# A change to a kernel

A Trainium2 kernel in raw Bass. Each change is traced through the code before it is run; then its result is given, and at the end why.

## The inputs

From the reference program:

~~~python
D_MODEL = 1024
BATCH = 1
SEQ = 512
DEPTH = 1
D_MIX = D_MODEL
HGRN_W = D_MIX // 2
CONV_W = D_MIX - HGRN_W
HGRN_HEADS = 4
HGRN_DV = HGRN_W // HGRN_HEADS
HGRN_DK = 128
HGRN_F = HGRN_HEADS * HGRN_DK
CONV_GROUPS = 8
CONV_K = 3
CHUNK = 64
MEM_LEN = 256
MEM_HEADS = 4
MEM_HD = D_MODEL // MEM_HEADS
D_FF = int(math.ceil(8 * D_MODEL / 3 / 256) * 256)
EPS = 1e-6
IN_COLS = 3 * HGRN_F // HGRN_F * 0 + HGRN_F + HGRN_F + HGRN_W + HGRN_W + 3 * CONV_W
MOBA_HEADS = 8
MOBA_HEAD_DIM = 64
MOBA_BLOCK = 256
MOBA_TOPK = 3
MOBA_Q_CHUNK = 16
MOBA_WIDTH = MOBA_HEADS * MOBA_HEAD_DIM
DIFF_HEADS = 4
DIFF_HEAD_DIM = 64
DIFF_Q_BLOCK = 128
DIFF_WIDTH = DIFF_HEADS * 2 * DIFF_HEAD_DIM
N_BRANCHES = 2
IN_COLS_2 = 3 * MOBA_WIDTH + 3 * DIFF_WIDTH + N_BRANCHES * D_MODEL
D_FF_2 = -(-8 * D_MODEL // (3 * 256)) * 256
NORM_EPS = 1e-6
SUBLN_EPS = 1e-5
ALIBI_MAX_BIAS = 8.0
NEG = -1e30
_drawn_inputs = setup_inputs
def setup_inputs(seed=0):
    out = dict(first_inputs(seed))
    for name, value in second_inputs(seed + 1).items():
        if name != "x":
            out[name + "_2"] = value
    return out
def setup_inputs(seed=0):
    import zlib
    import numpy as np
    out = dict(_drawn_inputs(seed))
    spreads = {}
    factors = {'ffn1_norm': 3.141,
     'lb_param': 8.0,
     'hgrn_out_norm': 5.346,
     'xattn_norm': 8.0,
     'mem_norm': 8.0,
     'ffn2_norm': 5.593,
     'lam_q1_2': 4.186,
     'lam_k1_2': 3.546}
    for name, (base, spread) in spreads.items():
        noise = np.random.default_rng([zlib.crc32(name.encode()), seed]).standard_normal(out[name].shape)
        drawn = base * np.exp(spread * noise) if base else spread * noise
        out[name] = __import__('jax').numpy.asarray(drawn.astype(out[name].dtype))
    for name, factor in factors.items():
        out[name] = (out[name] * factor).astype(out[name].dtype)
    return out
~~~

## The kernel

This version passes the check below. Parts that the changes do not touch are left out, as marked.

~~~python
import math
from contextlib import ExitStack
import concourse.bass as bass
from concourse import mybir
F32 = mybir.dt.float32
F32R = mybir.dt.float32r
I32 = mybir.dt.int32
ACT = mybir.ActivationFunctionType
ALU = mybir.AluOpType
AX_X = mybir.AxisListType.X
P = 128
T = 512
# ... lines 13 to 36 left out
FFN_UNITS = GATE_UNITS + DOWN_UNITS
MIX1_UNITS, SQUARE_UNITS, MIX2_UNITS, BRANCH_UNITS = 14, 4, 20, 4
ATT_ORDER = (("q", 0), ("q", 1), ("v", 0), ("v", 1), ("q", 2), ("q", 3), ("v", 2), ("v", 3))
ATT_UNITS = len(ATT_ORDER)
U_FFN1 = 0
U_MIX1 = U_FFN1 + FFN_UNITS
# ... lines 43 to 47 left out
U_MIX2 = U_FFN2 + FFN_UNITS
U_BRANCH = U_MIX2 + MIX2_UNITS
# ... lines 50 to 54 left out
MIX2_COLS = [256 * j for j in (0, 2, 1, 3, 4, 5, 6, 8, 7, 9)] + [256 * j for j in range(10, MIX2_UNITS)]
X_LOAD, X_FFN1, X_MIX1, X_ATT, X_FFN2, X_FINAL, X_MIX2 = range(7)
N_FFN1, N_MIX1, N_ATT, N_FFN2, N_MIX2, N_FFN3 = range(6)
S_FFN1, S_MIX1, S_ATT, S_FFN2, S_FINAL, S_POST2, S_FFN3 = range(7)
STREAMS = [(0 if g == S_FFN1 else 2 if g == S_FINAL else 1) for g in range(7)]
SUMS_BEFORE = [sum(STREAMS[:g]) for g in range(7)]
R_FFN1, R_MIX1, R_ATT, R_FFN2, R_FINAL, R_MIX2, R_POST2, R_FFN3 = range(8)
def square_count(g, c, w=0):
    return C * (SUMS_BEFORE[g] + w) + c + 1
def summed_count(g, w=0):
    return SUMS_BEFORE[g] + w + 1 + (g > S_FFN1)
# ... lines 66 to 71 left out
def two_blocks(nc, a, out):
    with ExitStack() as ctx:
# ... lines 74 to 94 left out
        tmp = [sb(f"tmp{s}", [P, T], F32) for s in range(2)]
# ... lines 96 to 99 left out
        sumsq = sb("sum_squares", [P, T], F32)
        rstd = sb("rstd", [P, T], F32)
# ... lines 102 to 110 left out
        KB = 1024
# ... lines 112 to 148 left out
        ga = at("gate_a", [P, C, T], F32, arena)
# ... lines 150 to 157 left out
        gb = at("gate_b", [P, C, T], F32, arena + 48 * KB)
# ... lines 159 to 176 left out
        bank = [ctx.enter_context(nc.psum_tensor(f"bank{b}", [P, 512], F32)) for b in range(8)]
        w_loaded = [sem("w_loaded0"), sem("w_loaded1")]
        w_hi_ready, w_lo_ready = sem("w_hi_ready"), sem("w_lo_ready")
        unit_done = sem("unit_done")
# ... lines 181 to 191 left out
        sq_ready, sq_added, sq_summed = sem("sq_ready"), sem("sq_added"), sem("sq_summed")
        ln_done, rstd_ready, final_steps = sem("ln_done"), sem("rstd_ready"), sem("final_steps")
# ... lines 194 to 215 left out
        m2_act, m2_dve, m2_tanh = sem("m2_act"), sem("m2_dve"), sem("m2_tanh")
# ... lines 217 to 238 left out
        def m2_emptied(v):
            if v in (4, 5, 10, 11):
                return m2_act, 4 * (v - 3 if v < 6 else v - 7)
            return m2_dve, 2 * (v + 1 - 2 * (v > 5) - 2 * (v > 11))
        def y1_order(v):
            order = {14: (4, 5, 6), 15: (7, 0), 16: (1, 2), 17: (3,)}.get(v, ())
            first = {14: 0, 15: 3, 16: 5, 17: 7}.get(v, 0)
            return [(first + n, c) for n, c in enumerate(order)]
        @block.sync
        def _(sp):
# ... lines 249 to 259 left out
            def load_pair(m):
                c, rows = (m % 8) // 2, slice(64 * (m % 2), 64 * (m % 2) + 64)
                sp.wait_ge(m2_dve, 4 + 4 * (c // 2) + (8 if m >= 8 else 0))
# ... lines 263 to 306 left out
            load_ffn(U_FFN1, a["ffn1_gate"][0], a["ffn1_up"][0], a["ffn1_down"][0])
            for j, c0 in enumerate(MIX1_COLS):
                load_square(U_MIX1 + j, a["w_in"][0], 0, c0)
                if j == 1:
                    sp.wait_ge(unit_done, U_MIX1)
# ... lines 312 to 324 left out
            for j, c0 in enumerate(MIX2_COLS):
                load_square(U_MIX2 + j, a["w_in_2"][0], 0, c0)
                if j == 1:
                    sp.wait_ge(unit_done, U_MIX2)
# ... lines 329 to 332 left out
            for j in range(BRANCH_UNITS):
# ... lines 334 to 337 left out
                if MIX2_UNITS + j - 5 < MAPS:
                    load_pair(MIX2_UNITS + j - 5)
# ... lines 340 to 343 left out
            sp.wait_ge(unit_done, U_FFN3 + GATE_UNITS)
# ... lines 345 to 351 left out
        def _(pool):
# ... lines 353 to 358 left out
            def add_squares(g, chunks=range(1, C)):
                for c in chunks:
# ... lines 361 to 364 left out
                    pool.tensor_tensor(sumsq[:, :], sumsq[:, :], sq[n % 2][:, :], ALU.add).then_inc(sq_added, 1)
# ... lines 366 to 381 left out
            for i in range(TT):
                pool.wait_ge(first_sq, i + 1)
                pool.tensor_scalar(sumsq[:, i * P:(i + 1) * P], ident[:, :], small[:, XSQ + i:XSQ + i + 1], None,
# ... lines 385 to 393 left out
            for g in (S_ATT, S_FFN2, S_FINAL):
                add_squares(g)
            pool.wait_ge(unit_done, U_MIX2)
# ... lines 397 to 407 left out
            pool.wait_ge(rstd_ready, R_POST2 + 1)
            for c in range(1, C, 2):
                if c > 1:
                    pool.wait_ge(x_ready, C * X_MIX2 + c - 1)
                pool.tensor_tensor(tmp[1][:, :], ypost[:, c, :], rstd[:, :], ALU.mult).then_inc(scaled_pool, 1)
# ... lines 413 to 416 left out
        def _(pe):
# ... lines 418 to 423 left out
            def dense_released(u, pair, xh, xl):
                unit_split(u)
                s = u % 2
                for m in range(2):
                    for k in range(C):
# ... lines 429 to 431 left out
                        if k == C - 1 or m:
                            mm.then_inc(unit_done if m and k == C - 1 else n_used, 1)
            def dense(u, pair, xh, xl, wait_x=None, width=T, hooks=None, order=range(C), released=0):
                unit_split(u)
                s = u % 2
                for n, k in enumerate(order):
# ... lines 438 to 443 left out
                    if n == C - 1:
                        mm.then_inc(unit_done, 1)
                    elif n < released:
# ... lines 447 to 449 left out
            def dense_tokens(u, pair, xh, xl, tiles, hooks=None):
# ... lines 451 to 453 left out
                for i in range(tiles):
                    acc = bank[pair + i // per][:, (i % per) * 256:(i % per) * 256 + 256]
                    for k in range(C):
# ... lines 457 to 461 left out
                        if i == tiles - 1 and k == C - 1:
                            mm.then_inc(unit_done, 1)
                        if hooks and k % 2 and (2 * i + k // 4) in hooks and k % 4 == 3:
                            hooks[2 * i + k // 4]()
            def sum_over_partitions(g, b=7, w=0):
                if g == S_FFN1:
                    pe.wait_ge(first_diag, TT)
                else:
                    pe.wait_ge(sq_added, add_count(g, C - 1, w))
                pe.matmul(bank[b][:, :], ones[:, :], (sumsq, rstd)[w][:, :], start=True, stop=True).then_inc(sq_summed, 1)
            def turn_rstd(b):
                for i in range(TT):
                    mm = pe.matmul(bank[b][:, i:i + 1], rstd[:, i * P:(i + 1) * P], ident[:, 0:1], start=True, stop=True)
# ... lines 475 to 483 left out
            def ffn_products(f, base, index, sums, tokens=False):
                h0 = FC * f
                def gate_up(u, j, par, jj, first, hooks=None):
# ... lines 487 to 489 left out
                    for k in range(C):
# ... lines 491 to 496 left out
                        if k == C - 1:
                            mm.then_inc(unit_done, 1)
                        if hooks and k in hooks:
                            hooks[k]()
                def turn_middle():
                    pe.wait_ge(rstd_ready, R_FFN3 + 1)
# ... lines 503 to 507 left out
                if f == 0:
# ... lines 509 to 516 left out
                        if k == 2:
                            turn_in(1)
                    mm.then_inc(unit_done, 1)
                    pe.wait_ge(gains_loaded, 16 * (len(GAIN_ROWS) - 1))
                    pe.wait_ge(x_ready, 3)
                    pe.transpose(bank[6][:, 0:GAINS], gain_rows[:, :], ident[0:GAINS, 0:GAINS]).then_inc(gains_t, 1)
                else:
                    gate_up(base, 0, base % 2, 0, True)
                if f == 0:
                    pe.wait_ge(x_ready, 6)
                if tokens:
# ... lines 528 to 534 stand in the diff
                def chunk(n):
                    if isinstance(n, int):
                        return hhi[:, n, :], hlo[:, n, :]
                    return (hhi[:, bass.ds(n, 1), :].rearrange("p o t -> p (o t)"),
                            hlo[:, bass.ds(n, 1), :].rearrange("p o t -> p (o t)"))
                def down(u, n, par, first=False, last=False):
                    pe.wait_ge(w_lo_ready, u + 1)
                    pe.wait_ge(h_ready, 2 * n + (h0 + 2))
                    for d in ([4, 5, 6, 7, 0, 1, 2, 3] if first else range(C)):
                        if first and d == 0:
                            pe.wait_ge(gu_scaled, 2 * (h0 + FC))
# ... lines 546 to 552 left out
                    mm.then_inc(unit_done, 1)
                def down_tokens(u, n, par, first=False, last=False):
# ... lines 555 to 572 left out
                    mm.then_inc(unit_done, 1)
# ... lines 574 to 585 left out
            def warm(n):
                for _ in range(n):
                    pe.matmul(bank[0][:, 0:P], ones[:, :], ident[:, :], start=True, stop=True)
            def turn_in(half):
                for i in range(TT):
                    pe.wait_ge(x_loaded[half][i], 16)
                    for c in range(4 * half, 4 * half + 4):
                        if i == 0 and c == 4:
                            pe.wait_ge(gain1_ready, 1)
                        if i == 0 and c > 5:
                            pe.wait_ge(x_ready, c - 5)
# ... lines 597 to 609 stand in the diff
                g = LEVELS * h + l
                pe.wait_ge(qk_ready, 2 * g + 2)
                L, z = 1 << l, qk[g % 2]
                if h and l == 5:
                    pe.wait_ge(o_copied, 2 * h)
                if h and l == 6:
                    pe.wait_ge(o_rstd, 2 * h - 1)
                if L < 32:
                    b, slot = (bank[4], l + 1) if l < 3 else (bank[5], l - 3)
                    for j in range(TT):
                        for m in range(4):
# ... lines 621 to 623 left out
                elif L == 32:
# ... lines 625 to 629 left out
                elif L == 64:
# ... lines 631 to 633 left out
                elif L == 128:
# ... lines 635 to 667 left out
            def hgrn_hooks(v):
# ... lines 669 to 684 left out
                for h in range(HEADS):
                    if v == 7 + 2 * h:
                        before = hooks.get(7)
                        hooks[7] = (lambda h, before: lambda: (before() if before else None, hgrn_out(h)))(h, before)
                return hooks
            for v in range(MIX1_UNITS + SQUARE_UNITS):
# ... lines 691 to 696 left out
                elif v < MIX1_UNITS:
# ... lines 698 to 702 left out
                if v == 0:
                    sum_over_partitions(S_MIX1)
# ... lines 705 to 707 left out
                if v == 1:
                    pe.wait_ge(mem_loaded, 16)
                    pe.wait_ge(rstd_ready, R_MIX1 + 1)
# ... lines 711 to 719 left out
            for j in range(SQUARE_UNITS):
# ... lines 721 to 727 left out
                elif j < SQUARE_UNITS - 1:
# ... lines 729 to 743 left out
            def att_turn(h):
                if h == 3:
                    pe.wait_ge(ax_ready, 6)
                elif h:
# ... lines 748 to 750 left out
                    for m in range(2):
                        mm = pe.transpose(bank[6 + m][:, i * P:(i + 1) * P], px[:, i, m * P:(m + 1) * P], ident[:, :])
                mm.then_inc(tx_done, 1)
            def att_out(h):
                pe.wait_ge(ptx_ready, 2 * h + 2)
                pe.wait_ge(vm_ready, 2 * h + 2)
                for c in range(2):
                    for m in range(2):
                        w0 = slice(h * 256 + c * P, h * 256 + c * P + P)
                        mm = products(bank[6 + c][:, :], vmh[:, m, w0], vml[:, m, w0], pth[:, m, :], ptl[:, m, :],
# ... lines 761 to 767 stand in the diff
                return {k: (lambda f, h: lambda: f(h))(*what) for k, what in hooks.items()}
            for p, (what, h) in enumerate(ATT_ORDER):
                if p >= 2:
                    last, lh = ATT_ORDER[p - 2]
                    pe.wait_ge(*((qx_scaled, 2 * lh + 2) if last == "q" else (vm_ready, 2 * lh + 2)))
                if what == "q":
# ... lines 774 to 781 stand in the diff
                else:
                    pe.wait_ge(x_ready, C * X_ATT + 2 * (j - 1))
                if j < SQUARE_UNITS - 1:
                    dense(U_O + j, 2 * (j % 2), nhi, nlo, (lambda k: pe.wait_ge(ax_ready, k + 1)) if j == 0 else None,
                          hooks=call(att_hooks[ATT_UNITS]) if j == 0 else None)
                else:
                    dense_released(U_O + j, 2 * (j % 2), nhi, nlo)
            ffn_products(1, U_FFN2, N_FFN2, S_FFN2)
            def map_qk(m, part):
                if part == 0:
                    pe.wait_ge(pair_ready, 2 * m + 2)
# ... lines 793 to 827 left out
                        lhs, rows = mv[:, j, 64 * m:64 * m + 64], slice(64 * (m % 2), 64 * (m % 2) + 64)
                    else:
                        h = (m - 8) // 2
                        lhs, rows = dv[:, j, P * h:P * h + P], slice(0, P)
                    mm = pe.matmul(bank[6][rows, P * j:T], lhs, ptm[:, KEYS_AT[j]:KEYS_AT[j] + T - P * j],
                                   start=(j == 0), stop=(j == TT - 1))
                mm.then_inc(av_done, 1)
            def map_sum(h):
                pe.wait_ge(yb_sq, h + 1)
                n = 8 + h
                pe.wait_ge(map_pt, 3 * n + 3)
# ... lines 839 to 853 stand in the diff
                    for part in range(3):
                        hooks[part] = (lambda m, part: lambda: map_qk(m, part))(m, part)
                if has_out(o):
                    for r in range(3):
                        hooks[3 + r] = (lambda o, r: lambda: map_turn(o, r))(o, r)
                    hooks[7] = (lambda o: lambda: map_out(o))(o)
                if has_out(v - 6) and v - 6 >= 8:
                    scores = hooks.get(2)
                    hooks[2] = (lambda scores, h: lambda: (scores() if scores else None, map_sum(h)))(scores, (v - 6 - 9) // 2)
                return hooks
            for v in range(MIX2_UNITS):
                if v >= 2:
                    pe.wait_ge(*m2_emptied(v - 2))
                if v in (4, 5, 10, 11):
                    dense_tokens(U_MIX2 + v, 2 * (v % 2), nhi, nlo, TT, map_hooks(v))
                else:
                    dense(U_MIX2 + v, 2 * (v % 2), nhi, nlo, after_norm(N_MIX2) if v == 0 else None, hooks=map_hooks(v),
                          released=4 if v == MIX2_UNITS - 1 else 0)
            for j in range(BRANCH_UNITS):
                u = U_BRANCH + j
                hooks = map_hooks(MIX2_UNITS + j)
# ... lines 875 to 877 left out
                for m in range(4):
                    if j == 0 and m % 2 == 0:
                        pe.wait_ge(*m2_emptied(MIX2_UNITS - 2 + m // 2))
                    if j == 1 or j == 3:
                        pe.wait_ge(br_a, 4 * (j // 2) + m + 1)
                    for k in range(4):
# ... lines 884 to 888 left out
                        if k == 3:
                            mm.then_inc(br_done if m < 3 else unit_done, 1)
# ... lines 891 to 905 left out
            pe.matmul(bank[6][:, :], ones[:, :], sumsq[:, :], start=True, stop=False)
            pe.wait_ge(sq_ready, square_count(S_POST2, C - 1))
            pe.matmul(bank[6][:, :], ones[:, :], sq[n % 2][:, :], start=False, stop=True).then_inc(sq_summed, 1)
            ffn_products(2, U_FFN3, N_FFN3, S_FFN3, tokens=True)
        @block.scalar
        def _(act):
            def split(par, half, first=False):
                act.wait_ge(w_loaded[par], 32 * half + (32 if par else 0))
                if not first:
                    act.wait_ge(unit_done, 2 * half + (par - 1))
                act.copy(whi[par][:, :], raw[par][:, :]).then_inc(w_hi_ready, 1)
            def split_unit(u):
                if u < UNITS:
                    split(u % 2, u // 2, first=(u < 2))
            def square(g, c, source, w=0, scale=1.0):
                n = add_count(g, c, w)
                if c == 0:
                    dst = (sumsq, rstd)[w]
# ... lines 924 to 927 left out
                act.activation(dst[:, :], source, ACT.Square, scale=scale).then_inc(sq_ready, 1)
            def feed(use, version, name, g, next_unit, released=None, last_unit=None, lag=0):
                for c in range(C + lag):
                    if c == C:
                        split_unit(next_unit)
# ... lines 933 to 936 left out
                    if released is not None:
                        if c < C - 1:
                            act.wait_ge(n_used, C * released + 1 + c + 1)
                        else:
                            act.wait_ge(unit_done, last_unit + 1)
                    act.activation(nhi[:, c, :], x[:, c, :], ACT.Copy, scale=gain(name, c)).then_inc(n_hi_ready, 1)
                    if c == C - 1 and not lag:
                        split_unit(next_unit)
                    if c >= lag:
                        square(g, c - lag, x[:, c - lag, :])
            def inverse_root(g, r, b=7, load=True):
                if load:
                    act.preload_act_table_set("natural_log_exp_and_others")
                act.wait_ge(sq_summed, summed_count(g))
                act.activation(sumsq[:, :], bank[b][:, :], ACT.Ln, scale=1.0 / D, bias=EPS).then_inc(ln_done, 1)
                act.wait_ge(ln_done, r + 1)
                act.activation(rstd[:, :], sumsq[:, :], ACT.Exp, scale=-0.5).then_inc(rstd_ready, 1)
            def ffn_steps(f, base):
                h0 = FC * f
                def gate_up(par, half, j, jj):
                    if not isinstance(j, int) or j:
                        split(par, half)
                    act.wait_ge(gu_scaled, 2 * j + (2 * h0 + 1))
                    act.activation(sq[jj][:, :], sq[jj][:, :], ACT.Silu).then_inc(silu_ready, 1)
                    if f == 2 and isinstance(j, int) and j == 0:
                        act.wait_ge(xt_turned, 2)
                        copy_turned(1, x_tok_a)
                    act.wait_ge(h_product, j + (h0 + 1))
                    if isinstance(j, int):
                        dst = hhi[:, j, :]
                    else:
                        dst = hhi[:, bass.ds(j, 1), :].rearrange("p o t -> p (o t)")
                    act.copy(dst, tmp[jj][:, :]).then_inc(h_hi_ready, 1)
                def copy_turned(i, dst):
                    for half in range(2):
                        act.copy(dst[:, i % 2, T * half:T * half + T],
                                 bank[4 + 2 * (i % 2) + half][:, :]).then_inc(xt_ready, 1)
                b = base + 2
                if f == 2:
                    act.wait_ge(xt_turned, 1)
                    copy_turned(0, x_tok_a)
                for j in range(2):
                    gate_up((b + j) % 2, (b + j) // 2, j, j)
                    if f == 2 and j == 1:
                        act.wait_ge(xt_turned, TT)
                        for i in (2, 3):
                            copy_turned(i, x_tok_b)
                with act.Fori(1, GATE_UNITS // 2) as i:
                    for j in range(2):
                        gate_up((b + j) % 2, i + (b + j) // 2, 2 * i + j, j)
                b = base + GATE_UNITS + 2
                with act.Fori(0, (DOWN_UNITS - 3) // 2) as i:
                    for j in range(2):
                        split((b + j) % 2, i + (b + j) // 2)
                for n in (DOWN_UNITS - 3, DOWN_UNITS - 2):
                    split_unit(b + n)
# ... lines 993 to 1008 left out
            for half in range(2):
                if half == 0:
                    first_split(0, 0)
                for c in range(4 * half, 4 * half + 4):
# ... lines 1013 to 1015 left out
                    act.activation(nhi[:, c, :], bank[X_BANK[c]][:, :], ACT.Copy, scale=gain("ffn1_norm", c)).then_inc(n_hi_ready, 1)
# ... lines 1017 to 1020 left out
            split_unit(1)
# ... lines 1022 to 1029 left out
            split_unit(2)
            inverse_root(S_FFN1, R_FFN1)
            act.wait_ge(small_steps, 4)
            act.activation(small[:, LBE:LBE + 8], small[:, LBE:LBE + 8], ACT.Exp).then_inc(lb_exp, 1)
            ffn_steps(0, U_FFN1)
# ... lines 1035 to 1057 left out
            for v in range(MIX1_UNITS + SQUARE_UNITS):
                u, pair = U_MIX1 + v, 2 * (v % 2)
                split_unit(u + 2)
                act.wait_ge(unit_done, u + 1)
                for b in range(2):
# ... lines 1063 to 1069 left out
                    elif v < 6:
                        for i in (2 * b, 2 * b + 1):
                            act.activation(hv[:, i, 256 * (v % 2):256 * (v % 2) + 256], src[:, 256 * (i % 2):256 * (i % 2) + 256],
                                           ACT.Copy, scale=small[:, RTOK + i:RTOK + i + 1]).then_inc(m1_act, 1)
                    elif 14 <= v < 18:
# ... lines 1075 to 1091 left out
                if v == 3:
                    act.wait_ge(mem_summed, 1)
                    act.activation(orstd[:, 0:MEM], bank[4][:, 0:MEM], ACT.Ln, scale=1.0 / D, bias=EPS).then_inc(mem_rstd, 1)
                    act.wait_ge(mem_rstd, 1)
                    act.activation(orstd[:, 0:MEM], orstd[:, 0:MEM], ACT.Exp, scale=-0.5).then_inc(mem_rstd, 1)
# ... lines 1097 to 1115 left out
                for h in range(HEADS):
                    if v == 7 + 2 * h:
                        act.wait_ge(o_summed, h + 1)
                        act.activation(orstd[:, :], bank[6][:, :], ACT.Ln, scale=1.0 / P, bias=EPS).then_inc(o_rstd, 1)
                        act.wait_ge(o_rstd, 2 * h + 1)
                        act.activation(orstd[:, :], orstd[:, :], ACT.Exp, scale=-0.5).then_inc(o_rstd, 1)
# ... lines 1122 to 1135 left out
            for j in range(SQUARE_UNITS):
                if j < 3:
                    split_unit(U_OUT1 + j + 2)
            feed(N_ATT, X_MIX1, "xattn_norm", S_ATT, U_ATT + 1, released=0, last_unit=U_ATT - 1)
            inverse_root(S_ATT, R_ATT)
# ... lines 1141 to 1154 left out
            def att_values(h, p):
                act.wait_ge(unit_done, U_ATT + p + 1)
# ... lines 1157 to 1168 left out
            for p, (what, h) in enumerate(ATT_ORDER):
                if what == "v":
                    att_values(h, p)
                elif p not in (1, 5):
# ... lines 1173 to 1175 left out
                split_unit(U_ATT + p + 2)
# ... lines 1177 to 1183 left out
                elif p == 4:
                    att_keep(1)
                    att_exp(2)
                elif p == 5:
                    att_pt(2)
                    act.wait_ge(unit_done, U_ATT + 6)
                    for c in range(4):
                        att_hi(c, qx[:, c, :])
                elif p == 7:
# ... lines 1193 to 1195 left out
                elif p == 6:
# ... lines 1197 to 1200 left out
            for j in range(SQUARE_UNITS):
                if j < 3:
                    split_unit(U_O + j + 2)
            feed(N_FFN2, X_ATT, "ffn2_norm", S_FFN2, U_FFN2 + 1, released=1, last_unit=U_FFN2 - 1)
            split_unit(U_FFN2 + 2)
            inverse_root(S_FFN2, R_FFN2)
            ffn_steps(1, U_FFN2)
            act.preload_act_table_set("natural_log_exp_and_others")
            for c in range(C):
                act.wait_ge(x_ready, C * X_FFN2 + c + 1)
                act.activation(nhi[:, c, :], x[:, c, :], ACT.Copy, scale=small[:, GG + c:GG + c + 1]).then_inc(n_hi_ready, 1)
                if c == C - 1:
                    split_unit(U_MIX2 + 1)
# ... lines 1214 to 1224 stand in the diff
            act.activation(rstd[:, :], rstd[:, :], ACT.Exp, scale=-0.5).then_inc(rstd_ready, 1)
            def map_exps(m):
                for n, i in enumerate((3, 2, 0, 1)):
                    act.wait_ge(map_neg, m + 1)
                    w = P * (i + 1)
                    p_ = pm[m % 2][:, TILE_AT[i]:TILE_AT[i] + w]
                    act.activation(p_, p_, ACT.Exp, bias=stat[:, m % 2, 1, i:i + 1],
                                   accum_out=stat[:, m % 2, 2, i:i + 1]).then_inc(map_exp, 1)
            def pair_split(m):
                act.wait_ge(pair_loaded[m % 2], 64 * (m // 2 + 1))
# ... lines 1235 to 1257 left out
            def map_root(h):
# ... lines 1259 to 1261 left out
                act.activation(yrstd[:, :], bank[7][:, :], ACT.Ln, scale=1.0 / P, bias=EPS_SUBLN).then_inc(yb_rstd, 1)
                act.wait_ge(yb_rstd, 2 * h + 1)
                act.activation(yrstd[:, :], yrstd[:, :], ACT.Exp, scale=-0.5).then_inc(yb_rstd, 1)
            def has_out(m):
                return 0 <= m < 8 or (8 <= m < MAPS and m % 2 == 1)
            def y2_hi_part(c):
                act.copy(nhi[:, c, :], (mq[:, c, :] if c < 4 else dq[:, c - 4, :])).then_inc(y2_hi, 1)
            for v in range(MIX2_UNITS + 2):
                if has_out(v - 5):
                    map_y(v - 5)
# ... lines 1272 to 1288 stand in the diff
                    if v == 2:
                        act.wait_ge(rstd_turned, 2)
                        act.copy(small[:, RTOK:RTOK + TT], bank[5][:, 0:TT]).then_inc(rtok_ready, 1)
                        act.wait_ge(rtok_ready, 2)
                if has_out(v - 5) and v - 5 >= 8:
                    map_root((v - 5 - 9) // 2)
                if 0 <= v - 2 < MAPS:
                    pair_split(v - 2)
                if has_out(v - 4):
                    map_copies(v - 4)
                if v == MIX2_UNITS - 2:
                    act.wait_ge(ya_copied, 8)
                    for c in range(4):
                        act.wait_ge(n_used, 2 * C + c + 1)
# ... lines 1303 to 1308 stand in the diff
                        y2_hi_part(c)
                if v == MIX2_UNITS:
                    act.wait_ge(y2_steps, 4)
                    y2_hi_part(7)
                if v == MIX2_UNITS + 1:
                    for c in range(4):
                        act.wait_ge(br_sum, c + 1)
                        act.copy(mhi[:, c, :], tmp[c % 2][:, :]).then_inc(br_hi, 1)
            split_unit(U_OUT2)
            for c in range(4, C):
                act.wait_ge(br_sum, c + 1)
                act.copy(mhi[:, c, :], tmp[c % 2][:, :]).then_inc(br_hi, 1)
            split_unit(U_OUT2 + 1)
            act.preload_act_table_set("natural_log_exp_and_others")
            for j in range(SQUARE_UNITS):
                split_unit(U_OUT2 + j + 2) if j < 3 else None
                for c in (2 * j, 2 * j + 1):
                    if c == C - 2:
                        act.wait_ge(n_used, 2 * C + 4 + 1)
                    else:
                        act.wait_ge(unit_done, U_OUT2 + j + 1)
                    src = bank[c % 4][:, :]
                    square(S_POST2, c, src, scale=0.5)
                    act.activation(ypost[:, c, :], src, ACT.Copy, scale=small[:, PG + c:PG + c + 1]).then_inc(ypost_ready, 1)
            inverse_root(S_POST2, R_POST2, 6, load=False)
            feed(N_FFN3, X_MIX2, "norm_ffn_pre_g_2", S_FFN3, U_FFN3 + 1, lag=3)
            split_unit(U_FFN3 + 2)
            inverse_root(S_FFN3, R_FFN3)
            ffn_steps(2, U_FFN3)
            act.preload_act_table_set("natural_log_exp_and_others")
            for i in range(TT):
                for half in range(2):
                    if i == TT - 1 and half:
                        act.wait_ge(unit_done, UNITS)
# ... lines 1343 to 1350 left out
                act.activation(root, root, ACT.Ln, scale=1.0 / D, bias=EPS).then_inc(y3_root, 1)
                act.wait_ge(y3_root, 2 * i + 1)
                act.activation(root, root, ACT.Exp, scale=-0.5).then_inc(y3_root, 1)
        @block.vector
        def _(dve):
# ... lines 1356 to 1358 left out
            def split_unit(u):
                if u < UNITS:
                    split(u % 2, u // 2)
# ... lines 1362 to 1367 left out
            def add_down(f, base, use, gain_at):
                for c in range(C):
                    if c < C - 1:
                        dve.wait_ge(down_done, (C - 1) * f + c + 1)
                    else:
                        dve.wait_ge(unit_done, base + FFN_UNITS)
# ... lines 1374 to 1377 left out
            def add_square(base, stage, use, name):
                for j in range(SQUARE_UNITS):
                    if j < 3:
                        split_unit(base + j + 2)
                    for c in (2 * j, 2 * j + 1):
                        if c == C - 2:
                            dve.wait_ge(n_used, C * stage + 1)
                        else:
                            dve.wait_ge(unit_done, base + j + 1)
# ... lines 1387 to 1392 left out
            def ffn_steps(f, base, root):
                h0 = FC * f
                def gate_up(par, half, j, jj, first):
                    if not isinstance(j, int) or j:
                        split(par, half)
                    dve.wait_ge(unit_done, 2 * half + (par - 1))
                    if not first:
                        dve.wait_ge(h_ready, j + (h0 - 1))
                    dve.tensor_tensor(sq[jj][:, :], bank[2 * jj][:, :], rstd[:, :], ALU.mult).then_inc(gu_scaled, 1)
                    dve.tensor_tensor(tmp[jj][:, :], bank[2 * jj + 1][:, :], rstd[:, :], ALU.mult).then_inc(gu_scaled, 1)
                    dve.wait_ge(silu_ready, j + (h0 + 1))
                    dve.wait_ge(gu_scaled, 2 * j + (2 * h0 + 2))
                    dve.tensor_tensor(tmp[jj][:, :], sq[jj][:, :], tmp[jj][:, :], ALU.mult).then_inc(h_product, 1)
                    dve.wait_ge(h_hi_ready, j + (h0 + 1))
                    if isinstance(j, int):
                        dst, hi = hlo[:, j, :], hhi[:, j, :].bitcast(F32)
                    else:
                        dst = hlo[:, bass.ds(j, 1), :].rearrange("p o t -> p (o t)")
                        hi = hhi[:, :, :].bitcast(F32)[:, bass.ds(j, 1), :].rearrange("p o t -> p (o t)")
                    dve.tensor_tensor(dst, tmp[jj][:, :], hi, ALU.subtract).then_inc(h_ready, 1)
                b = base + 2
                split_unit(b)
                dve.wait_ge(rstd_ready, root + 1)
                for j in range(2):
                    gate_up((b + j) % 2, (b + j) // 2, j, j, True)
                with dve.Fori(1, GATE_UNITS // 2) as i:
                    for j in range(2):
                        gate_up((b + j) % 2, i + (b + j) // 2, 2 * i + j, j, False)
                b = base + GATE_UNITS + 2
                with dve.Fori(0, (DOWN_UNITS - 3) // 2) as i:
                    for j in range(2):
                        split((b + j) % 2, i + (b + j) // 2)
                for n in (DOWN_UNITS - 3, DOWN_UNITS - 2):
                    split_unit(b + n)
# ... lines 1427 to 1456 left out
            split_unit(1)
            dve.wait_ge(gains_t, 1)
            dve.tensor_copy(gains[:, C:GAINS], bank[6][:, C:GAINS]).then_inc(gains_ready, 1)
            dve.wait_ge(gains_ready, 1)
            g0 = GAIN_AT["lb_param"]
            r0, r1 = gains[:, g0:g0 + 4], gains[:, g0 + 4:g0 + 8]
            dve.tensor_tensor(small[:, LB:LB + 4], r0, r1, ALU.max).then_inc(small_steps, 1)
            dve.wait_ge(small_steps, 1)
            dve.tensor_tensor(small[:, LBE:LBE + 4], r0, small[:, LB:LB + 4], ALU.subtract).then_inc(small_steps, 1)
            dve.tensor_tensor(small[:, LBE + 4:LBE + 8], r1, small[:, LB:LB + 4], ALU.subtract).then_inc(small_steps, 1)
            dve.tensor_scalar(small[:, SUBG:SUBG + 1], gain("diff_subln_g_2", 0), 1.0 - LAM_INIT, None, ALU.mult).then_inc(small_steps, 1)
            dve.tensor_tensor(small[:, GG:GG + C], gains[:, GAIN_AT["final_norm"]:GAIN_AT["final_norm"] + C],
# ... lines 1469 to 1474 stand in the diff
            dve.reciprocal(small[:, LB + 4:LB + 8], small[:, LB:LB + 4]).then_inc(small_steps, 1)
            dve.wait_ge(small_steps, 8)
            dve.tensor_tensor(small[:, LB:LB + 4], small[:, LBE:LBE + 4], small[:, LB + 4:LB + 8], ALU.mult).then_inc(small_steps, 1)
# ... lines 1478 to 1484 stand in the diff
                for l in levels:
                    g, L = LEVELS * h + l, 1 << l
                    dve.wait_ge(decay_ready, 2 * g + 2)
                    z = qk[g % 2][:, :]
                    dve.tensor_tensor(pairs(z, L, 1), pairs(z, L, 1), pairs(hq[:, h, :], L, 1), ALU.mult).then_inc(qk_ready, 1)
                    dve.tensor_tensor(pairs(z, L, 0), pairs(z, L, 0), pairs(hk[:, h, :], L, 0), ALU.mult).then_inc(qk_ready, 1)
            def near_scores(h):
                dve.wait_ge(diag_done, h + 1)
                dve.wait_ge(qk_used, LEVELS * h + 6)
                if h:
# ... lines 1495 to 1514 left out
            for v in range(MIX1_UNITS + SQUARE_UNITS):
                u, pair = U_MIX1 + v, 2 * (v % 2)
                split_unit(u + 2)
# ... lines 1518 to 1523 left out
                if v < 4 or v in (6, 7):
                    dve.wait_ge(rstd_ready, R_MIX1 + 1)
                    dve.wait_ge(unit_done, u + 1)
                    for b in range(2):
                        dve.tensor_tensor((hq, hf, None, hg)[v // 2][:, 2 * (v % 2) + b, :], bank[pair + b][:, :], rstd[:, :],
                                          ALU.mult).then_inc(m1_dve, 1)
                if v == 2:
                    dve.tensor_tensor(tmp[0][:, :], rstd[:, :], rstd[:, :], ALU.mult).then_inc(conv_pad, 1)
# ... lines 1532 to 1556 left out
                if v in (8, 9):
                    dve.wait_ge(unit_done, u + 1)
                    for b in range(2):
                        dve.tensor_tensor(cu[:, 2 * (v % 2) + b, 2:T + 2], bank[pair + b][:, :], tmp[0][:, :],
                                          ALU.mult).then_inc(m1_dve, 1)
                if v in (10, 11):
                    for b in range(2):
                        c = 2 * (v % 2) + b
                        dve.wait_ge(unit_done, u + 1)
                        dve.wait_ge(m1_dve, 12 + c + 1)
                        dve.tensor_tensor(cu[:, c, 2:T + 2], cu[:, c, 2:T + 2], bank[pair + b][:, :], ALU.mult).then_inc(m1_dve, 1)
                if v in (12, 13):
                    for b in range(2):
                        c = 2 * (v % 2) + b
                        dve.wait_ge(unit_done, u + 1)
# ... lines 1572 to 1587 left out
                if v in (10, 11):
                    for c in (2 * (v % 2), 2 * (v % 2) + 1):
# ... lines 1590 to 1596 left out
                        dve.tensor_tensor(cv[:, c, :], cv[:, c, :], rstd[:, :], ALU.mult).then_inc(conv_steps, 1)
# ... lines 1598 to 1602 left out
            split_unit(U_ATT + 1)
# ... lines 1604 to 1627 left out
            for p, (what, h) in enumerate(ATT_ORDER):
                if p == 6:
                    att_max(3)
                if what == "q":
                    if p == 0:
                        dve.wait_ge(rstd_ready, R_ATT + 1)
                    dve.wait_ge(unit_done, U_ATT + p + 1)
                    for b in range(2):
                        dve.scalar_tensor_tensor(qx[:, 2 * h + b, :], bank[2 * (p % 2) + b][:, :], 256.0 ** -0.5, rstd[:, :],
# ... lines 1637 to 1646 left out
                head = {3: 1, 4: 2, 6: 3}.get(p)
                split_unit(U_ATT + p + 2)
# ... lines 1649 to 1662 left out
                if p in (6, 7):
                    for c in range(2 * p - 8, 2 * p - 6):
                        att_lo(c, bank[6 + c % 2][:, :])
            add_square(U_O, 1, N_FFN2, "ffn2_norm")
            split_unit(U_FFN2 + 1)
            ffn_steps(1, U_FFN2, R_FFN2)
            add_down(1, U_FFN2, N_MIX2, lambda c: small[:, GG + c:GG + c + 1])
            split_unit(U_MIX2 + 1)
            for c in range(1, C):
                n = add_count(S_FINAL, c, 1)
# ... lines 1673 to 1684 stand in the diff
            def difference_factor():
                dve.wait_ge(lam_loaded, 64)
                for n in range(2):
                    dve.tensor_tensor_reduce(lams[:, :], lamv[:, 2 * n, :], lamv[:, 2 * n + 1, :], 1.0, 0.0, ALU.mult, ALU.add,
                                             small[:, LSUM + n:LSUM + n + 1]).then_inc(lam_steps, 1)
                    dve.wait_ge(lam_steps, n + 1)
                dve.wait_ge(lam_exp, 1)
                dve.tensor_tensor(small[:, NLAM:NLAM + 1], small[:, LEXP + 1:LEXP + 2], small[:, LEXP:LEXP + 1], ALU.subtract).then_inc(lam_steps, 1)
                dve.wait_ge(lam_steps, 3)
                dve.tensor_scalar(small[:, NLAM:NLAM + 1], small[:, NLAM:NLAM + 1], -LAM_INIT, None, ALU.add).then_inc(lam_steps, 1)
# ... lines 1695 to 1736 left out
            def branch(j):
                for m in range(4):
# ... lines 1739 to 1741 left out
                    else:
                        dve.wait_ge(unit_done, U_BRANCH + j + 1)
                    dve.wait_ge(m2_tanh, C * (j // 2) + c + 1)
                    if j < 2:
                        dve.scalar_tensor_tensor(ga[:, c, :], ga[:, c, :], 1.0, bank[m][:, :], ALU.add, ALU.mult).then_inc(br_a, 1)
                    else:
                        dve.scalar_tensor_tensor(gb[:, c, :], gb[:, c, :], 1.0, bank[(4 if j == 2 else 0) + m][:, :],
# ... lines 1749 to 1753 left out
                        dve.tensor_tensor(tmp[c % 2][:, :], ga[:, c, :], gb[:, c, :], ALU.add).then_inc(br_sum, 1)
# ... lines 1755 to 1758 left out
            def merged_lo(c):
                dve.wait_ge(br_hi, c + 1)
                dve.tensor_tensor(mlo[:, c, :], tmp[c % 2][:, :], mhi[:, c, :].bitcast(F32), ALU.subtract).then_inc(br_ready, 1)
# ... lines 1762 to 1765 left out
            for v in range(MIX2_UNITS + 2):
                if v not in (0, MIX2_UNITS - 1):
                    split_unit(U_MIX2 + v + 2)
                if v < MIX2_UNITS:
                    dve.wait_ge(unit_done, U_MIX2 + v + 1)
                    for b in range(2):
                        src, ch = bank[2 * (v % 2) + b][:, :], 2 * (v % 6 // 2) + b
                        if v in (0, 2, 6, 8):
                            dve.scalar_tensor_tensor((mq if v < 4 else dq)[:, ch, :], src, 64.0 ** -0.5, rstd[:, :],
                                                     ALU.mult, ALU.mult).then_inc(m2_dve, 1)
                        elif v in (1, 3, 7, 9):
                            dve.tensor_tensor((mk if v < 4 else dk)[:, ch, :], src, rstd[:, :], ALU.mult).then_inc(m2_dve, 1)
                        elif v >= 12:
                            if v == 16 and b == 0:
                                dve.wait_ge(av_done, 8)
                            dve.tensor_tensor((ga if v < 16 else gb)[:, 2 * (v % 4) + b, :], src, rstd[:, :],
                                              ALU.mult).then_inc(m2_dve, 1)
                if v == 3:
                    difference_factor()
                if v == MIX2_UNITS - 1:
                    map_softmax(MAPS - 1)
                    split_unit(U_MIX2 + v + 2)
                if v < 4:
                    for c in (2 * v, 2 * v + 1):
                        dve.scalar_tensor_tensor(x[:, c, :], x[:, c, :], gain("final_norm", c), sumsq[:, :],
# ... lines 1791 to 1795 left out
                if v == MIX2_UNITS - 2:
# ... lines 1797 to 1806 left out
                if v == MIX2_UNITS - 1:
# ... lines 1808 to 1810 left out
                if v == MIX2_UNITS:
# ... lines 1812 to 1814 left out
            split_unit(U_OUT2)
            branch(3)
            split_unit(U_OUT2 + 1)
            for j in range(SQUARE_UNITS):
                if j < 3:
                    split_unit(U_OUT2 + j + 2)
                for c in range(max(1, 2 * j), min(2 * j + 2, C - 1)):
# ... lines 1822 to 1824 left out
                    dve.tensor_tensor(sumsq[:, :], sumsq[:, :], sq[n % 2][:, :], ALU.add).then_inc(sq_added, 1)
            dve.wait_ge(rstd_ready, R_POST2 + 1)
            for c in range(C):
                if c % 2 == 0:
                    dve.tensor_tensor(tmp[0][:, :], ypost[:, c, :], rstd[:, :], ALU.mult).then_inc(scaled, 1)
# ... lines 1830 to 1832 left out
                dve.tensor_tensor(x[:, c, :], tmp[c % 2][:, :], x[:, c, :], ALU.add).then_inc(x_ready, 1)
# ... lines 1834 to 1836 left out
            split_unit(U_FFN3 + 1)
            ffn_steps(2, U_FFN3, R_FFN3)
# ... lines 1839 to 1875 left out
~~~

## The check

Each version is built for the chip and then run in the instruction-level simulator with its race detector on. The run must end, and the outputs must be finite and agree with the reference within bounds. A version can fail by a data race, a semaphore race, a deadlock, NaN or inf, wrong values, a read of memory that it has not written, or a refusal by the build. The simulator fills memory that was never written with NaN and refuses most reads of bytes that still belong to an earlier tile.

## Change 1, to the kernel above

~~~diff
--- before.py
+++ after.py
@@ -528,7 +528,7 @@
                     turn_x(0, 4)
                 gate_up(base + 1, 1, (base + 1) % 2, 1, True,
                         {2: lambda: sum_over_partitions(sums), 4: turn_middle, 7: turn_rest} if tokens
-                        else {5 if f == 0 else 1: lambda: sum_over_partitions(sums)})
+                        else {4 if f == 0 else 1: lambda: sum_over_partitions(sums)})
                 with pe.Fori(1, GATE_UNITS // 2) as i:
                     for j in range(2):
                         gate_up(2 * i + (base + j), 2 * i + j, (base + j) % 2, j, False)
@@ -597,13 +597,10 @@
                         mm = pe.transpose(bank[X_BANK[c]][:, i * P:(i + 1) * P], x_tok[:, i, c * P:(c + 1) * P], ident[:, :])
                         if i == TT - 1:
                             mm.then_inc(x_turned, 1)
-                    if half == 0:
-                        warm(3)
             pe.wait_ge(ident_steps, 2)
             warm(6)
             pe.wait_ge(gain1_loaded, 16)
             pe.transpose(bank[2][:, 0:C], gain_rows[0:C, :], ident[0:C, 0:C]).then_inc(gain1_t, 1)
-            warm(3)
             turn_in(0)
             ffn_products(0, U_FFN1, N_FFN1, S_FFN1)
             def hgrn_level(h, l):
@@ -761,7 +758,7 @@
                                       m == 0, m == 1)
                     mm.then_inc(ax_done, 1)
             scores, turn, output = att_scores, att_turn, att_out
-            att_hooks = [{}, {7: (scores, 0)}, {}, {0: (scores, 1), 3: (turn, 0)}, {2: (output, 0)},
+            att_hooks = [{}, {1: (sum_over_partitions, S_ATT), 7: (scores, 0)}, {}, {0: (scores, 1), 3: (turn, 0)}, {2: (output, 0)},
                          {1: (turn, 1), 3: (output, 1), 4: (scores, 2)}, {1: (turn, 2), 3: (scores, 3)},
                          {2: (output, 2)}, {1: (turn, 3), 3: (output, 3)}]
             def call(hooks):
@@ -774,8 +771,6 @@
                     dense(U_ATT + p, 2 * (p % 2), nhi, nlo, after_norm(N_ATT) if p == 0 else None, hooks=call(att_hooks[p]))
                 else:
                     dense_tokens(U_ATT + p, 2 * (p % 2), mnhi, mnlo, 2, call(att_hooks[p]))
-                if p == 0:
-                    sum_over_partitions(S_ATT)
             for j in range(SQUARE_UNITS):
                 if j < 2:
                     pe.wait_ge(vm_ready, 6 + 2 * j)
@@ -839,15 +834,16 @@
                 pe.matmul(bank[7][:, :], ones[:, :], ysq[:, :], start=True, stop=True).then_inc(yb_summed, 1)
             def has_out(m):
                 return 0 <= m < 8 or (8 <= m < MAPS and m % 2 == 1)
-            def sum_both():
+            def sum_final():
                 sum_over_partitions(S_FINAL, 6)
+            def sum_mixed():
                 sum_over_partitions(S_FINAL, 7, 1)
             def turn_both():
                 pe.wait_ge(final_steps, 3)
                 turn_rstd(5)
             def map_hooks(v):
                 if v < 4:
-                    return {1: {3: sum_both}, 2: {5: turn_both}}.get(v)
+                    return {1: {0: sum_final, 3: sum_mixed}, 2: {5: turn_both}}.get(v)
                 hooks = {}
                 m, o = v - 4, v - 5
                 if 0 <= m < MAPS:
@@ -1214,11 +1210,11 @@
                 square(S_FINAL, c, x[:, c, :])
             for c in range(C):
                 square(S_FINAL, c, x[:, c, :], 1, gain("final_norm", c))
-            split_unit(U_MIX2 + 2)
             act.wait_ge(sq_summed, summed_count(S_FINAL))
             act.activation(sumsq[:, :], bank[6][:, :], ACT.Ln, scale=1.0 / D, bias=EPS).then_inc(ln_done, 1)
             act.wait_ge(ln_done, R_FINAL + 1)
             act.activation(sumsq[:, :], sumsq[:, :], ACT.Exp, scale=-0.5).then_inc(rstd_ready, 1)
+            split_unit(U_MIX2 + 2)
             act.wait_ge(final_steps, 2)
             act.activation(rstd[:, :], rstd[:, :], ACT.Ln, scale=1.0 / D, bias=EPS).then_inc(ln_done, 1)
             act.wait_ge(ln_done, R_MIX2 + 1)
@@ -1272,17 +1268,14 @@
                 if v:
                     split_unit(U_MIX2 + v + 2)
                 if v < MIX2_UNITS:
-                    act.wait_ge(unit_done, U_MIX2 + v + 1)
+                    if v < 12:
+                        act.wait_ge(unit_done, U_MIX2 + v + 1)
                     for b in range(2):
                         if v in (4, 5, 10, 11):
                             for i in (2 * b, 2 * b + 1):
                                 act.activation((mv if v < 6 else dv)[:, i, 256 * (v % 2):256 * (v % 2) + 256],
                                                bank[2 * (v % 2) + b][:, 256 * (i % 2):256 * (i % 2) + 256],
                                                ACT.Copy, scale=small[:, RTOK + i:RTOK + i + 1]).then_inc(m2_act, 1)
-                        elif v >= 12:
-                            g_ = (ga if v < 16 else gb)[:, 2 * (v % 4) + b, :]
-                            act.wait_ge(m2_dve, 16 + 2 * (v - 12) + b + 1)
-                            act.activation(g_, g_, ACT.Tanh, scale=0.5).then_inc(m2_tanh, 1)
                     if v == 3:
                         act.wait_ge(lam_steps, 2)
                         act.activation(small[:, LEXP:LEXP + 2], small[:, LSUM:LSUM + 2], ACT.Exp).then_inc(lam_exp, 1)
@@ -1303,6 +1296,11 @@
                         y2_hi_part(c)
                 if 0 <= v - 3 < MAPS:
                     map_exps(v - 3)
+                if 12 <= v < MIX2_UNITS:
+                    for b in range(2):
+                        g_ = (ga if v < 16 else gb)[:, 2 * (v % 4) + b, :]
+                        act.wait_ge(m2_dve, 16 + 2 * (v - 12) + b + 1)
+                        act.activation(g_, g_, ACT.Tanh, scale=0.5).then_inc(m2_tanh, 1)
                 if v == MIX2_UNITS - 1:
                     for c in (4, 5, 6):
                         act.wait_ge(y2_steps, c - 3)
@@ -1469,6 +1467,7 @@
                               gains[:, GAIN_AT["norm_mix_pre_g_2"]:GAIN_AT["norm_mix_pre_g_2"] + C], ALU.mult).then_inc(small_steps, 1)
             dve.tensor_scalar(small[:, PG:PG + C], gains[:, GAIN_AT["norm_mix_post_g_2"]:GAIN_AT["norm_mix_post_g_2"] + C],
                               0.5, None, ALU.mult).then_inc(small_steps, 1)
+            ffn_steps(0, U_FFN1, R_FFN1)
             dve.wait_ge(lb_exp, 1)
             dve.tensor_tensor(small[:, LB:LB + 4], small[:, LBE:LBE + 4], small[:, LBE + 4:LBE + 8], ALU.add).then_inc(small_steps, 1)
             dve.wait_ge(small_steps, 7)
@@ -1478,7 +1477,6 @@
             dve.wait_ge(small_steps, 9)
             dve.tensor_scalar(small[:, OMLB:OMLB + 4], small[:, LB:LB + 4], -1.0, 1.0, ALU.mult, ALU.add).then_inc(small_steps, 1)
             dve.wait_ge(small_steps, 10)
-            ffn_steps(0, U_FFN1, R_FFN1)
             add_down(0, U_FFN1, N_MIX1, named("mix_norm"))
             split_unit(U_MIX1 + 1)
             def hgrn_levels(h, levels):
@@ -1673,12 +1671,12 @@
                 dve.wait_ge(sq_ready, square_count(S_FINAL, c, 1))
                 dve.wait_ge(sq_added, n - 1)
                 dve.tensor_tensor(rstd[:, :], rstd[:, :], sq[n % 2][:, :], ALU.add).then_inc(sq_added, 1)
+            dve.wait_ge(rstd_ready, R_FINAL + 1)
+            dve.tensor_tensor(tmp[0][:, :], sumsq[:, :], sumsq[:, :], ALU.mult).then_inc(final_steps, 1)
+            dve.wait_ge(final_steps, 1)
+            dve.wait_ge(sq_summed, summed_count(S_FINAL, 1))
+            dve.tensor_tensor(rstd[:, :], tmp[0][:, :], bank[7][:, :], ALU.mult).then_inc(final_steps, 1)
             split_unit(U_MIX2 + 2)
-            dve.wait_ge(sq_summed, summed_count(S_FINAL, 1))
-            dve.wait_ge(rstd_ready, R_FINAL + 1)
-            dve.tensor_tensor(rstd[:, :], sumsq[:, :], sumsq[:, :], ALU.mult).then_inc(final_steps, 1)
-            dve.wait_ge(final_steps, 1)
-            dve.tensor_tensor(rstd[:, :], rstd[:, :], bank[7][:, :], ALU.mult).then_inc(final_steps, 1)
             dve.wait_ge(rstd_ready, R_MIX2 + 1)
             dve.tensor_tensor(rstd[:, :], rstd[:, :], sumsq[:, :], ALU.mult).then_inc(final_steps, 1)
             dve.wait_ge(final_steps, 3)
~~~

### Trace

1. Hunks in order.
 - FFN hook: the f == 0 sum moves from k = 5 to k = 4 of unit 1 (bank 7, `first_diag`).
 - Start-up: two `warm(3)` calls go (bank 0, no semaphore).
 - Attention: `sum_over_partitions(S_ATT)` moves from after p = 0 into p = 1, hook 1 (bank 7, `sq_added`, `sq_summed`).
 - Final norm on PE: `sum_both` splits into `sum_final` (bank 6, hook 0) and `sum_mixed` (bank 7, hook 3), both in v = 1.
 - ACT: `split_unit(U_MIX2 + 2)` moves behind the first Ln/Exp pair.
 - ACT loop: the `unit_done` wait stays only for v < 12; Tanh on `ga`/`gb` moves behind `map_exps`.
 - DVE: `ffn_steps(0, ...)` moves ahead of the lower-bound chain.
 - DVE: `sumsq*sumsq` goes to `tmp[0]`, and the split moves after the `rstd` product.

2. First sum at k = 4. Can bank 7 still hold transposed input? Unit 1 follows all of unit 0 on PE, and `pe.wait_ge(x_ready, 6)` precedes it. `c > 5` waiting for `x_ready` at `c - 5`, c = 4 waiting for `gain1_ready` (bank 2) and the bank 6 gain transpose waiting for `x_ready` 3 fit chunks 0 to 3 in banks 4 to 7, so bank 7 is free at count 4. `X_BANK` itself is left out, but both the old and new hooks sit behind the same waits, and k = 4 adds no removed wait. `first_diag` comes from Pool, fed by squares that do not need unit 1. No cycle is introduced.

3. Removed `warm` calls. They only write bank 0 and increment nothing. `pe.wait_ge(ident_steps, 2)` and `warm(6)` stay ahead of the gain transpose. No reader of their result is printed, and unit 0 starts its own group. Nothing hangs on them.

4. Attention sum.
 - `call` turns `(sum_over_partitions, S_ATT)` into `f(S_ATT)`, so b = 7, w = 0, the same arguments as before.
 - Can p = 1 start before the norm is ready? It needs the split of U_ATT+1. ACT's `feed` does `split_unit(next_unit)` at c = 7, before `inverse_root(S_ATT, R_ATT)`; DVE does `split_unit(U_ATT + 1)` before its attention loop. Both wait for unit U_ATT-1, already done.
 - p = 1 now writes banks 2 and 3 before the `sq_added` wait. Their last readers are the output units' add steps that raise `x_ready`. p = 0 consumes the normalised chunks, chunk 7 included, each made after `x_ready`, so those reads are finished.
 - `scores` 0 stays at hook 7 and needs scaled q, hence `rstd_ready`, hence the sum at hook 1, which is earlier on PE. p = 0's DVE scaling waits for `rstd_ready` but p = 1 has no evacuation wait (`if p >= 2`). No cycle.

5. Final sums, counts. `STREAMS` = [0,1,1,1,2,1,1], so `SUMS_BEFORE[S_FINAL]` = 3; `summed_count(S_FINAL)` = 5 and with w = 1 it is 6. `sum_final` makes 5 and `sum_mixed` makes 6, in PE order. Could DVE's `sq_added` increments satisfy the first wait? DVE waits for `sq_added` at n - 1 before each add, so its first add follows Pool's last count. The waits keep their meaning.

6. Final sums, progress.
 - v = 1 needs unit U_MIX2+1: ACT splits it at c = 7 before the w = 1 squares, DVE before its w = 1 adds. Hook 0 then waits for Pool's adds; hook 3 waits for DVE's adds.
 - ACT takes count 5, Ln from bank 6 and Exp into `sumsq`, raising `rstd_ready`. Its moved split wants `unit_done` at u - 1 = U_MIX2+1, that is, unit U_MIX2 finished, which happened before v = 1.
 - DVE wakes on `R_FINAL + 1`, squares, waits for `final_steps` 1, then for `sq_summed` 6, which needs only PE's v = 1 up to k = 3.
 - DVE splits U_MIX2+2, then waits for `R_MIX2 + 1`; ACT gets there through `final_steps` 2. v = 2's split is complete on both sides before `turn_both` waits for `final_steps` 3. No cycle.

7. Final sums, memory.
 - Is `rstd` overwritten while PE reads it? The DVE product into `rstd` sits behind `sq_summed` 6, raised by the matmul that reads `rstd` and writes bank 7. The old first write to `rstd` is gone.
 - `sumsq`: PE's read finishes at count 5 before ACT's Ln overwrites it.
 - Bank 6 at hook 0: its last user is the FFN down accumulation, read by `add_down`; squares of all eight x chunks follow `x_ready`, so Pool's last add covers it.
 - `tmp[0]`: the last printed users are FFN2 gate steps. ACT's copy ends at `h_hi_ready`, which DVE waits for; DVE's subtract ends at `h_ready`, which PE waits for before down units, whose `unit_done` DVE awaits in `add_down`. The next printed writer of `tmp[0]` is `branch`, on DVE and much later. `add_down`'s body is partly left out, so its own use of `tmp` is not visible.
 - The product reads one PSUM input (bank 7) and one SBUF input; the square reads SBUF only, in fp32. Both are legal.

8. Removed ACT `unit_done` wait for v >= 12. Could `pair_split`, whose body is partly left out, lean on it to reuse a buffer? At the top of each v > 0 stands `split_unit(U_MIX2 + v + 2)`, whose `split` waits for `unit_done` at u - 1 = U_MIX2 + v + 1, the same value. For v = 12, 16 and 19 it is U_MIX2+13, +17 and +20. The removed wait was redundant.

9. Tanh placement.
 - `m2_dve` reaches 16 after v = 0..3 and 6..9; v = 12 waits for 17 and 18, v = 16 for 25 and 26, v = 19 for 31 and 32. Tanh order is unchanged, so `m2_tanh` counts keep their chunks.
 - Cycle at v = 18? ACT's `map_exps(15)` waits for `map_neg` 16, which DVE produces in `map_maxima(15)` at v = 18 after emptying unit 18. PE's `m2_emptied` for those units is `m2_dve`, not tanh.
 - Cycle at v = 19? ACT's `map_copies(15)` now precedes the last tanh and matches `map_turn(15)` in branch unit 0. That unit waits for `m2_emptied` 18 and 19. Unit 1 waits for `br_a`, needing `m2_tanh` 1 to 8 at most, made by ACT in v = 12 to 15. Nothing before the last tanh needs counts 15 or 16; only `branch` reads `m2_tanh`, with `C*(j // 2) + c + 1`.
 - `ga`/`gb` are read by `branch` after `m2_tanh`, so the later in-place writes remain ordered.

10. DVE FFN1 move. ACT waits for `small_steps` 4 before `lb_exp` and its own `ffn_steps(0)`. DVE issues max (1), two subtracts (2, 3) and SUBG (4) ahead of the moved call, so ACT proceeds. The FFN reads no `LB` bytes. Afterwards `lb_exp` is up, the chain runs steps 7 to 10, and `wait_ge(small_steps, 10)` still precedes `add_down(0, ...)`, so the mix stage, which needs `x_ready`, comes after the bounds. Pool lines that might wait on `small_steps` are left out.

11. No fault is found. The riskiest new access is DVE's write of `rstd` from `tmp[0]` and bank 7; `dve.wait_ge(sq_summed, summed_count(S_FINAL, 1))` closes it. The latest-tanh order is the riskiest for progress and closes through `br_a` needing only early tanh counts. The forecast is a pass.

Verdict before the run: it passes the check (chance of passing: 88 in 100).

### Result

The version passed the check. It also gave the right result on a Trainium2 chip.

## Why change 1 passed

A near version failed with a data race:

~~~text
RaceCondition: Single-core race (core 0)
WRITE(rstd_71) without proper synchronization with prior op READ(rstd_71) which is PE instruction #5679, but this WRITE is only synchronized with PE instructions through #5660.
Prior Instruction I-4892 :  PE Matmult wait:S[sq_added]>=35 out=[dt.float32@bank7_set:[[512, 128], [1, 512]]] in=[dt.float32@rstd_71_set:[[512, 128], [1, 512]], dt.float32@ones_73_set:[[128, 128], [1, 128]]] start_tensor_calc=True stop_tensor_calc=True tile_size=(128, 128) tile_position=(0, 0)  update:S[sq_summed]++1
[cut]
~~~

From that version to this one:

~~~diff
--- before.py
+++ after.py
@@ -1673,8 +1673,8 @@
                 dve.tensor_tensor(rstd[:, :], rstd[:, :], sq[n % 2][:, :], ALU.add).then_inc(sq_added, 1)
             dve.wait_ge(rstd_ready, R_FINAL + 1)
-            dve.tensor_tensor(rstd[:, :], sumsq[:, :], sumsq[:, :], ALU.mult).then_inc(final_steps, 1)
+            dve.tensor_tensor(tmp[0][:, :], sumsq[:, :], sumsq[:, :], ALU.mult).then_inc(final_steps, 1)
             dve.wait_ge(final_steps, 1)
             dve.wait_ge(sq_summed, summed_count(S_FINAL, 1))
-            dve.tensor_tensor(rstd[:, :], rstd[:, :], bank[7][:, :], ALU.mult).then_inc(final_steps, 1)
+            dve.tensor_tensor(rstd[:, :], tmp[0][:, :], bank[7][:, :], ALU.mult).then_inc(final_steps, 1)
             split_unit(U_MIX2 + 2)
             dve.wait_ge(rstd_ready, R_MIX2 + 1)
~~~

The change could most easily have broken at the reuse of `rstd`. `rstd` holds the second set of summed squares, which `sum_mixed` reads on PE as the moving operand of the bank 7 matmul at hook 3 of v = 1. Once the sums are split, `rstd_ready` at `R_FINAL + 1` depends only on `sum_final` and ACT's Ln and Exp on bank 6, so it says nothing about the later matmul.

The near version wrote `sumsq * sumsq` into `rstd` right after that wait. The message shows the result: a WRITE of `rstd_71` with PE Matmult I-4892 as the unsynchronised reader. That instruction waits for `sq_added` >= 35, writes bank 7 and increments `sq_summed`, which fits `sum_mixed`: `add_count` is not printed, but each stream up to `S_FINAL` has seven adds (`range(1, C)`), and the three streams before `S_FINAL` plus its own two give 7 * 5 = 35.

Here the square goes to `tmp[0]`, and the first DVE write of `rstd` after the sums follows `dve.wait_ge(sq_summed, summed_count(S_FINAL, 1))`, count 3 + 1 + 1 + 1 = 6, which that matmul itself raises. The kernel before the change wrote `rstd` first too, but behind that same `sq_summed` wait. The rule comes from the message and code: a write is ordered by a wait on the reader's own increment, on a later matmul's where the reader is a matmul, or on a step that itself follows one of these.

The trace in hindsight. The forecast was right. Step 7 decided it: it names the removed early write of `rstd` and the `sq_summed` 6 wait, and step 5's counts 5 and 6 recount correctly. Step 9's m2_dve counts also recount: 17, 18, 25, 26, 31 and 32.

Step 2 rested on the left-out `X_BANK`, step 7 on `add_down`'s partly left-out body for `tmp[0]`, and step 10 on left-out Pool lines. Step 4 used left-out code for the reads of banks 2 and 3.

The pass settles those doubts for the simulator's checks, the `tmp[0]` reuse included; the chip run separately gave the right result.

To carry over. When one step that produced two sums is split so that a consumer can start after the first, check every buffer which that consumer overwrites against the reader of the second sum, and find a wait that proves that reader complete, such as one on its own increment, before the write.
